# A change to a kernel

A Trainium2 kernel in raw Bass. Each change is traced through the code before it is run; then its result is given, and at the end why.

## The inputs

From the reference program:

~~~python
D_MODEL = 2048
BATCH = 1
SEQ = 256
DEPTH = 1
DEC_BATCH = 8
DEC_SEQ = 4
PAST_LEN = 2048
PAGE_SIZE = 128
D_MIX = D_MODEL
D_MLSTM = D_MIX // 2
N_HEADS = 4
HEAD_DIM = D_MLSTM // N_HEADS
D_CONV = D_MIX - D_MLSTM
CONV_WIDTH = 31
D_FF = 5632
CHUNK = 64
EPS = 1e-6
FFN_RES = 0.5
D_IN = 4 * D_MLSTM + 2 * D_CONV + 2 * N_HEADS
kernel_name = "hymba_mlstm_conformerconv_macaron_step"
_drawn_inputs = setup_inputs
def setup_inputs(seed: int = 0) -> dict:
    key = jax.random.key(seed)
    ks = iter(jax.random.split(key, 40))
    nrm = lambda shape, s: jax.random.normal(next(ks), shape, jnp.float32) * s
    gain = lambda shape: 1.0 + nrm(shape, 0.05)
    Lr = DEPTH
    b_f = jnp.broadcast_to(jnp.linspace(3.0, 6.0, N_HEADS, dtype=jnp.float32), (Lr, N_HEADS)) + nrm((Lr, N_HEADS), 0.01)
    return {
        "x_prompt": nrm((BATCH, SEQ, D_MODEL), 1.0),
        "x_sample": nrm((DEC_BATCH, DEC_SEQ, D_MODEL), 1.0),
        "state_mlstm_C": nrm((Lr, DEC_BATCH, N_HEADS, HEAD_DIM, HEAD_DIM), 0.1),
        "state_mlstm_n": nrm((Lr, DEC_BATCH, N_HEADS, HEAD_DIM), 0.1),
        "state_mlstm_m": nrm((Lr, DEC_BATCH, N_HEADS), 1.0),
        "state_conv": nrm((Lr, DEC_BATCH, CONV_WIDTH - 1, D_CONV), 0.5),
        "g_ffn1_pre": gain((Lr, D_MODEL)),
        "w_ffn1_gate": nrm((Lr, D_MODEL, D_FF), D_MODEL ** -0.5),
        "w_ffn1_up": nrm((Lr, D_MODEL, D_FF), D_MODEL ** -0.5),
        "w_ffn1_down": nrm((Lr, D_FF, D_MODEL), D_FF ** -0.5),
        "g_ffn1_post": gain((Lr, D_MODEL)),
        "g_mix_pre": gain((Lr, D_MODEL)),
        "w_in": nrm((Lr, D_MODEL, D_IN), D_MODEL ** -0.5),
        "b_igate": nrm((Lr, N_HEADS), 0.1),
        "b_fgate": b_f,
        "w_dw": nrm((Lr, CONV_WIDTH, D_CONV), CONV_WIDTH ** -0.5),
        "b_dw": nrm((Lr, D_CONV), 0.02),
        "g_conv_ln": gain((Lr, D_CONV)),
        "b_conv_ln": nrm((Lr, D_CONV), 0.02),
        "w_out": nrm((Lr, D_MIX, D_MODEL), D_MIX ** -0.5),
        "g_mix_post": gain((Lr, D_MODEL)),
        "g_ffn2_pre": gain((Lr, D_MODEL)),
        "w_ffn2_gate": nrm((Lr, D_MODEL, D_FF), D_MODEL ** -0.5),
        "w_ffn2_up": nrm((Lr, D_MODEL, D_FF), D_MODEL ** -0.5),
        "w_ffn2_down": nrm((Lr, D_FF, D_MODEL), D_FF ** -0.5),
        "g_ffn2_post": gain((Lr, D_MODEL)),
    }
def setup_inputs(seed=0):
    import zlib
    import numpy as np
    out = dict(_drawn_inputs(seed))
    spreads = {}
    factors = {'b_dw': 3.473, 'b_conv_ln': 7.614, 'g_ffn2_post': 3.455}
    for name, (base, spread) in spreads.items():
        noise = np.random.default_rng([zlib.crc32(name.encode()), seed]).standard_normal(out[name].shape)
        drawn = base * np.exp(spread * noise) if base else spread * noise
        out[name] = __import__('jax').numpy.asarray(drawn.astype(out[name].dtype))
    for name, factor in factors.items():
        out[name] = (out[name] * factor).astype(out[name].dtype)
    return out
~~~

## The kernel

This version passes the check below. Parts that the changes do not touch are left out, as marked.

~~~python
from contextlib import ExitStack
import concourse.bass as bass
import concourse.mybir as mybir
import numpy as np
F32 = mybir.dt.float32
F32R = mybir.dt.float32r
ALU = mybir.AluOpType
ACT = mybir.ActivationFunctionType
AX_X = mybir.AxisListType.X
P = 128
D_MODEL = 2048
D_FF = 5632
SEQ = 256
NB, NT = 8, 4
NS = NB * NT
TOK = SEQ + NS
H, DH = 4, 256
DC = DH // P
D_MLSTM = H * DH
D_CONV = D_MODEL - D_MLSTM
TAPS = 31
# ... lines 22 to 25 left out
CH = 8
# ... lines 27 to 35 left out
NEXT_SPLITS = {4: 5, 5: 8, 6: 10, 7: 12, 8: 14, 9: 15}
NEXT_LOW = {4: 7, 5: 9, 6: 11, 7: 13, 8: 15, 9: 16, 10: 16, 11: 16}
# ... lines 38 to 43 stand in the diff
DOWN_PIECES = [XC * n // CH for n in FF_HALVES]
FFN_PIECES = sum(UP_PIECES) + sum(DOWN_PIECES)
# ... lines 46 to 48 left out
OUT_P, OUT_T = EARLY_P + H * HEAD_TILES * XC // CH, EARLY_T + H * HEAD_TILES
# ... lines 50 to 57 left out
R_BM, R_EM, R_WI, R_GK, ROWS = 0, TOK, 2 * TOK, 2 * TOK + NS, 3 * TOK + NS
# ... lines 59 to 68 left out
GATE_M = 32
TAP_PAIRS = (4, 3, 3, 4)
TAPS_FROM = (13, 10, 10, 10)
LATE = (2, 0, 0, 3)
# ... lines 73 to 76 left out
Q_GROUP = 4
# ... lines 78 to 80 left out
        for n, kind in enumerate(("a0", "b0", "a1", "b1")):
            if (h, kind) != EARLY:
                kinds[CONV_AT[h] // 2 + n] = (h, kind)
        for n, kind in enumerate(("k0", "k1", "v0", "v1", "q0", "q1")):
            kinds[KEYS_AT[h] // 2 + n] = (h, kind)
        for n, kind in enumerate(("o0", "o1")):
            kinds[GATE_O_AT[h] // 2 + n] = (h, kind)
    return kinds
TILE_KINDS = tile_kinds()
def tile_of(h, kind):
    return EARLY_T if (h, kind) == EARLY else HEAD_T + TILE_KINDS.index((h, kind))
# ... lines 92 to 107 left out
        self.eng, self.sem, self.base, self.k, self.i, self.per = eng, sem, 0, 0, None, 0
# ... lines 109 to 117 left out
def hybrid_layer_kernel(nc, stream, x_in, vecs, gate_w, gate_vec, c_in, n_in, conv_in,
                        y_out, cp_out, np_out, cs_out, ns_out, m_out, conv_out):
    with ExitStack() as ctx:
        def sb(name, shape, dt=F32):
            return ctx.enter_context(nc.sbuf_tensor(name, shape, dt))
        def sem(name):
            return ctx.enter_context(nc.semaphore(name))
# ... lines 125 to 131 left out
        ident = sb("ident", [P, P])
# ... lines 133 to 141 left out
        scr = sb("scr", [P, 7, TOK])
        arena = [-(-nc.sbuf_base // 32) * 32]
        pad_bytes = -(-4 * PADT // 32) * 32
        def place(name, shape, dt=F32, where=None):
            t = nc.alloc_sbuf_tensor_at(name, shape, dt, offset=where if where is not None else arena[0])
            if where is None:
                arena[0] += -(-4 * int(np.prod(shape[1:])) // 32) * 32
            return t
# ... lines 150 to 156 stand in the diff
        y_at = arena[0]
        y = place("y", [P, XC, TOK])
# ... lines 159 to 163 left out
        qkvo = place("qkvo", [P, 4, DC, TOK])
        yc = place("yc", [P, CC, TOK])
        c_at = arena[0]
        C = place("C", [P, NB, DC, DH])
# ... lines 168 to 172 left out
        cpr = place("cpr", [P, DC, DH])
        bc = place("bc", [P, 2, ROWS])
        vtok = place("vtok", [P, 2, DH])
        k4 = place("k4", [P, DH], F32R)
        v4 = place("v4", [P, DH], F32R)
        vs = place("vs", [P, DH])
# ... lines 179 to 186 left out
        gwt_at = vm_at + 4 * 5 * TOK
# ... lines 188 to 194 stand in the diff
        prod_at = arena[0]
        prod = place("prod", [P, NT, NB, TAPS])
# ... lines 197 to 212 left out
        gv = place("gv", [H, 2 + NB])
# ... lines 214 to 219 stand in the diff
        kv4 = cpr[:, :, :].rearrange("p c e -> p (c e)").rearrange("p (a c m) -> p a c m", a=2, c=DC)
        psum = ctx.enter_context(nc.psum_tensor("bank", [P, 8, 512], F32))
        bank = [psum[:, i, :] for i in range(8)]
# ... lines 223 to 235 left out
        tile_evicted = sem("tile_evicted")
# ... lines 237 to 250 left out
        rows_stored, bc_landed = sem("rows_stored"), [sem(f"bc_landed{n}") for n in range(2)]
# ... lines 252 to 256 left out
        tr_done, dec_hi, dec_lo, vm_ready, tr_evicted = (sem("tr_done"), sem("dec_hi"), sem("dec_lo"),
                                                         sem("vm_ready"), sem("tr_evicted"))
        kv4_ready = sem("kv4_ready")
# ... lines 260 to 262 left out
        sc_done, st_ready, num_done, rden_ready, ro_ready = (sem("sc_done"), sem("st_ready"), sem("num_done"),
                                                             sem("rden_ready"), sem("ro_ready"))
        osig_ready, hm_ready, hm_hi, mix_ready, kg_ready = (
            sem("osig_ready"), sem("hm_ready"), sem("hm_hi"), sem("mix_ready"), sem("kg_ready"))
# ... lines 267 to 275 left out
                                                  sem("x_second"))
# ... lines 277 to 285 stand in the diff
            return vec[:, k:k + 1]
# ... lines 287 to 299 left out
        def conv_a(h, j):
            return scr[:, j if h == 0 else 0, :]
        def conv_b(h, j):
            return scr[:, 5 + j if h == 0 else 1, :]
# ... lines 304 to 362 left out
        def _(pe):
# ... lines 364 to 377 left out
            def project(T, g, tper, gper, i, between=None):
                tile_start(T, tper, i)
                for n in range(XC // CH):
                    piece_start(g + n, gper, i)
                    for j in range(CH):
                        k = n * CH + j
                        last = multiply(T, g + n, j, k, xh, xl, k == 0, k == XC - 1)
# ... lines 385 to 388 left out
            def project_first(T, g, x_from):
# ... lines 390 to 412 left out
                for k in range(1, XC):
# ... lines 414 to 430 left out
                    for t, n, j in blocks:
                        last = pe.matmul(out[t], whi[:, w[t], cols[t]], xl[:, k, :], start=False, stop=k == XC - 1)
                        if j == CH - 1:
                            last.then_inc(piece_done, 1)
            def keep_warm(n, out=bank[0]):
                for _ in range(n):
                    pe.matmul(out[:, 0:P], ones[:, :], ones[:, :], start=True, stop=True)
            def feature_sums():
                pe.matmul(bank[4][:, 0:TOK], ones[:, :], y[:, 0, :], start=True, stop=True).then_inc(norm_sum, 1)
            def token_sums(src, first, last, rest=0):
                for c, lo in enumerate(BLOCKS):
                    if rest and c == 1:
                        pe.wait_ge(sq_rest, rest)
                    mm = pe.matmul(bank[4][:, c:c + 1], src[:, lo:lo + P], ones[:, 0:1],
                                   start=first and c == 0, stop=last, skip_group_check=True)
                if last:
                    mm.then_inc(norm_sum, 1)
            def post_norm(stage, banks):
# ... lines 449 to 451 left out
                token_sums(sq[:, 1, :], False, True, stage + 1)
# ... lines 453 to 459 stand in the diff
                        mm = pe.transpose(bank[b][:, lo:lo + P], nfac[:, c:c + 1].broadcast_to([P, P]), ident[:, :])
                    mm.then_inc(norm_row, 1)
            def down(T, g, tiles, n_chunks, tper, gper, i, h_from, half):
                for f in range(tiles * n_chunks):
# ... lines 464 to 470 left out
                    last = multiply(T + t, g + f // CH, f % CH, k, hh, hl, k == 0 and not (kept and half),
                                    k == n_chunks - 1 and not (kept and half == 0), LAST_BANK if kept else None)
                    if f % CH == CH - 1:
                        last.then_inc(piece_done, 1)
            def ffn(g, T, h_from, x_from, sums):
                for half, n in enumerate(FF_HALVES):
# ... lines 477 to 506 left out
            def gate_parts():
# ... lines 508 to 511 left out
                for r in range(XC // Q_GROUP):
                    for j in range(Q_GROUP):
                        mm = pe.matmul(bank[7][GATE_M * j:GATE_M * (j + 1), 0:TOK], gwt[:, r * Q_GROUP + j, :],
                                       x[:, r * Q_GROUP + j, :], start=r == 0, stop=r == XC // Q_GROUP - 1,
                                       skip_group_check=True, tile_position=(0, GATE_M * j))
                mm.then_inc(gates_part, 1)
            def gate_sums():
                pe.wait_ge(sel_ready, 2)
                pe.wait_ge(gates_kept, 1)
                pe.matmul(bank[7][0:NS + H, 0:TOK], sel[:, :], scr[:, 4, :], start=True, stop=True).then_inc(gates_done, 1)
            def token_columns():
                pe.wait_ge(args_ready, 1)
                pe.wait_ge(rows_ready, 5)
                pe.wait_ge(tile_evicted, tile_of(0, "k1") + 1)
                turn8 = ident[0:NS + H, 0:2 * NS].rearrange("p (a m) -> p a m", m=NS)[:, :, 0:H]
                for t in range(3):
                    mm = pe.matmul(bank[7][:, 2 * H * t:2 * H * (t + 1)], both[:, t * P:(t + 1) * P], turn8,
                                   start=True, stop=True)
                mm.then_inc(colT_done, 1)
            def to_token_major(h):
                pe.wait_ge(kv4_ready, h + 1)
# ... lines 533 to 535 left out
                for j, src in enumerate((2, 1)):
                    for c in range(DC):
# ... lines 538 to 550 stand in the diff
                k, q = qkvo[:, 1, :, :], qkvo[:, 0, :, :]
                for lo, n, s, l in ((0, SEQ, 0, 0), (SEQ, P, P, P)):
# ... lines 553 to 555 left out
                for c in range(DC):
                    mm = pe.matmul(bank[7][:, SEQ + P:SEQ + P + NS], kv4[:, 0, c, :], q[:, c, SEQ:TOK],
                                   start=(c == 0), stop=(c == DC - 1))
                mm.then_inc(sc_done, 1)
            def query_memory(h):
# ... lines 561 to 565 left out
                for r in range(NB // Q_GROUP):
                    for c in range(DC):
                        for j in range(Q_GROUP):
                            mm = pe.matmul(bank[4][NS * j:NS * (j + 1), 0:DH], qw[:, c, r, :],
# ... lines 570 to 572 left out
                mm.then_inc(qc_done, 1)
            def denominators(h):
                pe.wait_ge(st_ready, h + 1)
                pe.wait_ge(sums_ready, h + 1)
                out = bank[7]
                pe.matmul(out[:, 0:P], ones[:, :], st[:, 0:P], start=True, stop=False, skip_group_check=True)
# ... lines 579 to 587 stand in the diff
                    pe.matmul(out[:, 0:SEQ], vtok[:, 0, cols], st[:, 0:SEQ], start=True, stop=False,
                              skip_group_check=True)
                    pe.matmul(out[:, P:SEQ], vtok[:, 1, cols], st[:, SEQ:SEQ + P], start=False, stop=True,
                              skip_group_check=True)
                    pe.matmul(out[:, SEQ:TOK], qct[:, cols], st[:, SEQ + P:SEQ + P + NS], start=False, stop=True,
                              skip_group_check=True).then_inc(num_done, 1)
            def update_memory(h, b):
# ... lines 595 to 599 left out
                out = bank[4 if b % 2 else 7]
                for c in range(DC):
# ... lines 602 to 628 stand in the diff
                pe.matmul(bank[4][:, 0:TOK], ones[:, :], ysum[:, :], start=True, stop=True).then_inc(ln_sum, 1)
            def ln_squares():
# ... lines 631 to 660 left out
            for p in range(MIX_FROM, MIX):
# ... lines 662 to 667 left out
                for j in range(CH):
                    k = p % 2 * CH + j
                    last = multiply(T, g, j, k, xh, xl, k == 0, k == XC - 1)
# ... lines 671 to 681 left out
            for n in range(4 * early):
# ... lines 683 to 689 left out
                last = multiply(OUT_T + q, OUT_P + p, j, k, mh, ml, k == 0, False)
                if j == CH - 1:
                    last.then_inc(piece_done, 1)
                between(MIX + p, j)
            for n in range(4 * CC):
# ... lines 695 to 700 left out
                last = multiply_conv(OUT_T + q, OUT_P + 3 + p, j, k, False)
                if j == CH - 1:
                    last.then_inc(piece_done, 1)
                between(MIX + 3 + p, j)
            piece_start(OUT_P + 7, 0, None)
            pe.wait_ge(mix_ready, 2 * H)
            for q in range(4):
                for n in range(DC):
                    last = multiply(OUT_T + q, OUT_P + 7, DC * q + n, early + n, mh, ml, False, n == DC - 1)
                if q < 3:
                    last.then_inc(out0_done, 1)
            last.then_inc(piece_done, 1)
            def out_half(T, g, lo, i):
                piece_start(g, 8, i)
                for j in range(CH):
                    if lo:
                        last = multiply_conv(T, g, j, j, j == CH - 1)
                    else:
                        last = multiply(T, g, j, j, mh, ml, j == 0, False)
                last.then_inc(piece_done, 1)
# ... lines 721 to 726 left out
            post_norm(1, (4, 5))
# ... lines 728 to 740 stand in the diff
                if g >= PIECES:
# ... lines 742 to 745 left out
                act.activation(whi[:, g % SLOTS, :], raw[:, g % SLOTS, :], ACT.Copy).then_inc(hi_ready, 1)
            def load_table(k, func):
                act.activation(warm[:, k:k + 1], ones[:, 0:1], func)
            def pre_root(k):
                act.wait_ge(norm_sum, k + 1)
                act.activation(scr[:, 6, :], bank[4][:, 0:TOK], ACT.Sqrt, scale=1.0 / D_MODEL, bias=eps[:, 0:1])\
# ... lines 752 to 756 left out
            def early_operands(pre, post):
                act.activation(scr[:, 0, :], x[:, 0, :], ACT.Copy, scale=gain(pre, 0)).then_inc(old_first, 1)
                act.activation(y[:, 1, :], y[:, 1, :], ACT.Copy, scale=gain(post, 1)).then_inc(y_second, 1)
            def x_operands(g, pre, stage, splits):
                n_new, n_x = (XC - 2) * stage, XC * (stage + 1)
                act.wait_ge(norm_row, 2 * stage + 2)
                act.activation(rpost[:, :], bank[5][:, 0:TOK], ACT.Copy).then_inc(rpost_ready, 1)
                for c in range(1, XC):
# ... lines 765 to 767 left out
                    if c == 1:
                        act.wait_ge(x_ready, n_x + 1)
                        act.activation(x[:, 0, :], bank[6][:, 0:TOK], ACT.Copy).then_inc(x_first, 1)
# ... lines 771 to 774 left out
                    act.activation(xh[:, c, :], x[:, c, :], ACT.Copy, scale=gain(pre, c)).then_inc(x_hi, 1)
# ... lines 776 to 779 left out
            def first_operands():
# ... lines 781 to 799 left out
                act.activation(whi[:, 1, HALF:PIECE], raw[:, 1, HALF:PIECE], ACT.Copy).then_inc(hi_ready, 1)
# ... lines 801 to 809 left out
            def ffn(g, T, f_from, sq_from, norm_at):
                for half, n in enumerate(FF_HALVES):
                    def gate_up(i, T, f, k, before, after):
                        for p in before:
                            split_hi(p, 8, i)
                        act.wait_ge(tile_evicted, at(T + 1, 4, i))
                        if i is not None or f >= 1:
                            act.wait_ge(gated, at(f, 2, i))
                        act.activation(scr[:, 2, :], scr[:, f % 2, :], ACT.Sigmoid).then_inc(sig_ready, 1)
# ... lines 819 to 821 left out
                        act.activation(hh[:, k, :], scr[:, 4, :], ACT.Copy).then_inc(h_hi, 1)
# ... lines 823 to 835 left out
                            gate_up(i, T + 2 * jj, f_from + jj, i * 2 + jj, (g4 + 3, g4 + 4), (g4 + 5, g4 + 6))
# ... lines 837 to 843 stand in the diff
                    if half == 0:
# ... lines 845 to 851 left out
            def last_squares(src):
                act.activation(sq[:, 1, 0:P], src[:, 0:P], ACT.Square).then_inc(sq_ready, 1)
                act.activation(sq[:, 1, P:TOK], src[:, P:TOK], ACT.Square).then_inc(sq_rest, 1)
            def down_body(g, T, tiles, n, per, i, half, sq_from, d0, norm_at):
                t = 0
                for p in range(per):
                    split_hi(g + p + LOOK, per, i)
                    if (p + 1) * CH >= (t + 1) * n:
                        if half == 1:
# ... lines 861 to 865 left out
                            if c < XC - 1:
                                act.wait_ge(tile_evicted, T + t + 1)
                                src = y[:, c, :]
                            else:
                                act.wait_ge(piece_done, g + per)
                                src = bank[LAST_BANK][:, 0:TOK]
                            act.wait_ge(ssq_added, SQ_BUFS + sq_from + c - 1)
                            if c < XC - 1:
                                act.activation(sq[:, c % 2, :], src, ACT.Square).then_inc(sq_ready, 1)
# ... lines 875 to 896 left out
            def gate_rows():
# ... lines 898 to 906 left out
                act.dma_start(row_copy[:, 0:R_GK], rows[:, :]).then_inc(rows_stored, 16)
                act.dma_start(row_copy[:, R_GK:ROWS], rowg[:, 0:TOK]).then_inc(rows_stored, 16)
            def conv_part(h, c):
                if h == 0 and c == 9:
                    act.wait_ge(tile_evicted, tile_of(0, "b1") + 1)
                    act.activation(scr[:, 2:4, :], scr[:, 5:7, :], ACT.Sigmoid).then_inc(sigb_ready, 2)
                if h and c in (4, 8):
                    j = int(c > 4)
                    act.wait_ge(tile_evicted, tile_of(h, f"b{j}") + 1)
                    act.wait_ge(u_ready, 2 * h + j)
                    act.activation(scr[:, 2, :], scr[:, 1, :], ACT.Sigmoid).then_inc(sigb_ready, 1)
# ... lines 918 to 920 left out
                    act.dma_start(upad[:, :, DEC_AT:UP_W], conv_in[h]).then_inc(hist_landed, 16)
# ... lines 922 to 927 stand in the diff
                if k == 6 and h:
# ... lines 929 to 934 left out
                if h == 0 and k == 6:
                    act.wait_ge(rows_stored, 32)
                    spread_rows(0)
                    spread_rows(1)
                if k == 9:
# ... lines 940 to 945 left out
                    act.activation(wt[:, 0:SEQ], bc[:, h % 2, R_BM:R_BM + SEQ], ACT.Exp, bias=col[:, 0, h:h + 1])
                    act.activation(wt[:, SEQ:SEQ + P], bc[:, h % 2, R_BM + P:R_BM + SEQ], ACT.Exp, bias=col[:, 2, h:h + 1])
# ... lines 948 to 950 left out
                if k == 8:
                    act.wait_ge(tile_evicted, tile_of(h, "v1") + 1)
                    for n in range(2):
                        last = act.activation(kv4[:, n, :, :].rearrange("p c (j t) -> p c j t", j=P // NS),
# ... lines 955 to 961 stand in the diff
                    if h:
                        act.wait_ge(qc_evicted, h)
# ... lines 964 to 980 stand in the diff
                    for b in range(4 * (k - 12), 4 * (k - 11)):
                        act.activation(vm[:, b, :], v4[:, :].bitcast(F32), ACT.Copy, scale=mask[:, b:b + 1])\
# ... lines 983 to 986 left out
            def gate_part(h, o):
                if o in (2, 4):
                    e = o // 2 - 1
                    act.wait_ge(tile_evicted, tile_of(h, f"o{e}") + 1)
# ... lines 991 to 994 left out
                    act.activation(qkvo[:, 3, e, :], scr[:, 3, :], ACT.Sigmoid).then_inc(osig_ready, 1)
                if o in ((7, 7) if h == H - 1 else (5, 7)):
                    for e in (0, 1) if h == H - 1 else ((o - 5) // 2,):
                        act.wait_ge(hm_ready, 2 * h + e + 1)
                        act.activation(mh[:, h * DC + e, :], bank[5 + e][:, 0:TOK], ACT.Copy).then_inc(hm_hi, 1)
            def ln_part(p):
                if p == MIX - 6:
# ... lines 1002 to 1007 left out
                    act.activation(scr[:, 0, :], yc[:, 7, :], ACT.Square).then_inc(ln_sq, 1)
                if p == MIX - 3:
                    act.wait_ge(ln_var, 1)
                    act.activation(scr[:, 2, :], scr[:, 1, :], ACT.Sqrt).then_inc(ln_sd, 1)
# ... lines 1012 to 1043 left out
            def out_squares(t, first, i):
                act.wait_ge(tile_evicted, at(OUT_T + t + 1, 4, i))
                act.wait_ge(ssq_added, at(SQ_BUFS + XC - 1 + t - 1, 4, i))
                if first:
                    act.wait_ge(mix_ready, 2 * H)
# ... lines 1049 to 1062 left out
            last = bank[(OUT_T + XC - 1) % 4][:, 0:TOK]
# ... lines 1064 to 1066 left out
            last_squares(last)
            act.activation(y[:, XC - 1, :], last, ACT.Copy).then_inc(tile_evicted, 1)
# ... lines 1069 to 1097 stand in the diff
            link = chain.link
            def split_lo(g, per=0, i=None):
# ... lines 1100 to 1104 left out
            def pre_factor(k):
                dve.wait_ge(norm_sd, k + 1)
                dve.reciprocal(rstd[:, :], scr[:, 6, :]).then_inc(rstd_ready, 1)
# ... lines 1108 to 1198 left out
            def evict_scaled(T, tper, i, out, k=None):
                src = bank[tile_bank(T)][:, 0:TOK]
# ... lines 1201 to 1244 left out
            def down_body(g, T, tiles, n, per, i, half, d0):
                t = 0
                for p in range(per):
                    split_lo(g + p + LOOK, per, i)
                    if (p + 1) * CH >= (t + 1) * n:
                        t += 1
                        if d0 + t == XC:
                            if half == 0:
                                dve.memset(mark[:, :], 0.0).then_inc(tile_evicted, 1)
# ... lines 1254 to 1256 left out
                        src = bank[(T + t - 1) % 4][:, 0:TOK]
                        if half == 0:
                            ins = dve.tensor_copy(out, src)
                        else:
                            ins = dve.tensor_tensor(out, src, out, ALU.add)
                        ins.then_inc(tile_evicted, 1)
            def evict(p):
                h, kind = TILE_KINDS[p // 2 - 1]
                T = HEAD_T + p // 2 - 1
                j = int(kind[1])
                src = bank[tile_bank(T)][:, 0:TOK]
                dve.wait_ge(piece_done, HEAD_P + p)
                if kind[0] == "a":
                    if h:
                        dve.wait_ge(u_ready, 2 if (h, j) == (1, 1) else 2 * h + j)
                    ins = dve.tensor_tensor(conv_a(h, j), src, rstd[:, :], ALU.mult)
                elif kind[0] == "b":
                    if h:
                        dve.wait_ge(sigb_ready, 2 * h + j)
                    ins = dve.tensor_tensor(conv_b(h, j), src, rstd[:, :], ALU.mult)
                elif kind[0] == "k":
# ... lines 1278 to 1283 stand in the diff
                else:
                    if 2 * h + j:
                        dve.wait_ge(osig_ready, 2 * h + j)
                    ins = dve.tensor_tensor(scr[:, 3, :], src, rstd[:, :], ALU.mult)
                ins.then_inc(tile_evicted, 1)
# ... lines 1289 to 1317 left out
            for k in range(2):
                last = dve.tensor_scalar(padded(igp, k), compact(raw_i, k), gv[:, 0:1], None, ALU.add)
# ... lines 1320 to 1325 left out
            for row in (lfm, lfb):
                for k in range(2):
                    last = dve.scalar_tensor_tensor(out=padded(row, k), in0=compact(g_f, k), scalar=0.0,
                                                    in1=compact(log_f, k), op0=ALU.min, op1=ALU.subtract)
            link(last)
            dve.wait_ge(tile_evicted, EARLY_T + 1)
# ... lines 1332 to 1354 left out
            def tap(h, j, k):
# ... lines 1356 to 1362 left out
                else:
                    dve.wait_ge(tap_chain, n - 1)
                    ins = dve.scalar_tensor_tensor(out=out, in0=up_prompt(j, SEQ, k), scalar=w, in1=acc,
# ... lines 1366 to 1371 stand in the diff
                        dve.wait_ge(red_ready, n)
                    windows = bass.AP(upad, j * UP_W + DEC_AT, [[2 * UP_W, P], [1, NT], [DEC_W, NB], [1, TAPS]])
                    taps = bass.AP(vec, V_TAP + n * TAPS, [[VEC, P], [0, NT], [0, NB], [1, TAPS]])
                    dve.tensor_tensor(prod[:, :, :, :], windows, taps, ALU.mult).then_inc(prod_ready, 1)
                    dve.wait_ge(prod_ready, n + 1)
                    y_dec = yc[:, n, SEQ:TOK].rearrange("p (b t) -> p t b", t=NT)
                    dve.tensor_reduce(y_dec, prod[:, :, :, :], AX_X, ALU.add).then_inc(red_ready, 1)
# ... lines 1379 to 1397 left out
            def head_part(h, k):
                late = LATE[h] > 0
                if k == 7 and h == 0:
                    dve.wait_ge(colT_done, 1)
# ... lines 1402 to 1407 stand in the diff
                        dve.scalar_tensor_tensor(out=v4[r:r + NS, :], in0=bank[7][r:r + NS, 0:DH],
# ... lines 1409 to 1411 left out
                    dve.tensor_tensor(k4[half, :], bank[7][half, DH:2 * DH], k4[half, :].bitcast(F32), ALU.subtract)\
                       .then_inc(dec_lo, 1)
                if k == 12:
                    dve.wait_ge(tile_evicted, tile_of(h, "q1") + 1)
                    dve.wait_ge(bc_landed[h % 2], 16 * (h // 2 + 1))
                    if h:
                        dve.wait_ge(num_done, 3 * h)
                    n, groups = Q_GROUP * NT, NB // Q_GROUP
                    w = bc[:, h % 2, R_WI:R_GK].rearrange("p (r i) -> p r i", r=groups).unsqueeze(1)
                    link(dve.tensor_tensor(bass.AP(qw, 0, [[DC * groups * NS, P], [groups * NS, DC], [NS + n, groups], [1, n]]),
                                           qkvo[:, 0, :, SEQ:TOK].rearrange("p c (r i) -> p c r i", r=groups),
                                           w.broadcast_to([P, DC, groups, n]), ALU.mult))
                    for r in range(groups):
                        old = n0[:, h, :, Q_GROUP * r:Q_GROUP * (r + 1)].unsqueeze(3).broadcast_to([P, DC, Q_GROUP, NT])
                        last = dve.tensor_tensor(qwn[:, :, n * r:n * (r + 1)].rearrange("p c (b t) -> p c b t", t=NT),
                                                 qw[:, :, r, n * r:n * (r + 1)].rearrange("p c (b t) -> p c b t", t=NT),
                                                 old, ALU.mult)
                    link(last)
                    dve.tensor_tensor(qwn[:, 0, :], qwn[:, 0, :], qwn[:, 1, :], ALU.add).then_inc(qw_ready, 1)
                if k == 13:
                    dve.wait_ge(sc_done, h + 1)
                    dve.wait_ge(w_ready, h + 1)
                    if h:
                        dve.wait_ge(num_done, 3 * h)
# ... lines 1436 to 1442 stand in the diff
                                      again[:, P:P + NS].rearrange("p (r j t) -> p r j t", j=Q_GROUP, t=NT),
                                      own, ALU.add).then_inc(st_ready, 1)
                    dve.tensor_tensor(scr[:, 4, P:SEQ], again[:, 0:P], st[:, P:SEQ], ALU.add)
                    dve.tensor_tensor(scr[:, 4, SEQ:TOK], again[:, P:P + NS], qwn[:, 0, :], ALU.add)\
                       .then_inc(sums_ready, 1)
                if k == (16 if late else 15):
                    dve.wait_ge(qc_done, h + 1)
                    dve.wait_ge(turn_ready, 2)
                    dve.scalar_tensor_tensor(out=qct[:, :], in0=bank[4][:, 0:DH], scalar=turn[:, 0:1], in1=vs[:, :],
# ... lines 1452 to 1454 left out
                if k == 14 and not late:
                    new_normaliser(h)
                if k == 15:
                    dve.wait_ge(num_done, 3 * h + 1)
                    den = bank[7][:, 0:TOK]
                    link(dve.scalar_tensor_tensor(out=scr[:, 4, :], in0=den, scalar=-1.0,
                                                  in1=bc[:, h % 2, R_EM:R_EM + TOK], op0=ALU.mult, op1=ALU.max))
                    dve.tensor_tensor(scr[:, 4, :], den, scr[:, 4, :], ALU.max).then_inc(den_ready, 1)
                    dve.wait_ge(den_ready, h + 1)
                    dve.reciprocal(scr[:, 4, :], scr[:, 4, :]).then_inc(rden_ready, 1)
                first = k - 16 - LATE[h]
                for b in ((0, 1, 2), (3, 4), (5, 6, 7))[first] if 0 <= first < 3 else ():
                    dve.wait_ge(cu_done, NB * h + b + 1)
                    src = bank[4 if b % 2 else 7][:, :]
# ... lines 1469 to 1474 left out
            def new_normaliser(h):
                dve.wait_ge(kg_ready, h + 1)
# ... lines 1477 to 1483 left out
            def gate_part(h, o):
                late = h == H - 1
# ... lines 1486 to 1496 left out
            def ln_part(p):
# ... lines 1498 to 1511 left out
                if p == MIX - 3:
                    dve.wait_ge(ln_sqsum, 1)
                    dve.wait_ge(sigb_ready, 2 * H)
                    dve.tensor_scalar(scr[:, 1, :], mean, 1.0 / D_CONV, EPS, ALU.mult, ALU.add).then_inc(ln_var, 1)
# ... lines 1516 to 1534 left out
            for p in range(MIX_FROM, MIX + 8):
# ... lines 1536 to 1543 left out
                if p >= MIX:
                    ln_part(p)
# ... lines 1546 to 1558 stand in the diff
                    if p >= 4:
                        dve.wait_ge(piece_done, at(OUT_P + p + 1, 8, i))
# ... lines 1561 to 1575 left out
        def _(pool):
# ... lines 1577 to 1676 left out
            for n, (cm, step) in enumerate(((1, 0), (-1, 1))):
                for r in range(NB // Q_GROUP):
                    for lo, hi, at0 in ((0, 3, NS), (3, 4, 12 - (NS + NT) * 3)):
                        last = pool.affine_select(out=turns[:, r, lo:hi, :], in_=turns[:, r, lo:hi, :],
# ... lines 1681 to 1683 left out
                last.then_inc(cap_ready if n else pool_chain, 1)
# ... lines 1685 to 1688 left out
            def conv_part(h, c):
                for j in ((0, 1) if c == 11 else ()) if h == 0 else {7 if h == 1 else 5: (0,), 9: (1,)}.get(c, ()):
# ... lines 1691 to 1695 left out
                    a, sig = qkvo[:, 3, 0, :] if (h, f"a{j}") == EARLY else conv_a(h, j), conv_sig(h, j)
# ... lines 1697 to 1705 left out
            def head_part(h, k):
                if k == 8:
# ... lines 1708 to 1711 left out
                    pool.tensor_tensor(wt[:, SEQ + P:SEQ + P + NS], bc[:, h % 2, R_BM + SEQ:R_BM + TOK], cap[:, :], ALU.add)\
                        .then_inc(cap_added, 1)
# ... lines 1714 to 1720 stand in the diff
                if k == 10:
                    pool.wait_ge(w_exp, h + 1)
# ... lines 1723 to 1725 left out
            def gate_part(h, o):
                if o in (3, 5):
# ... lines 1728 to 1730 left out
                    pool.tensor_tensor(qkvo[:, 3, e, :], qkvo[:, 3, e, :], scr[:, 4, :], ALU.mult).then_inc(ro_ready, 1)
# ... lines 1732 to 1767 left out
def _pieces(w, order):
    chunks = w.reshape(w.shape[0] // P, P, w.shape[1] // P, P)
    flat = np.array(order).reshape(-1, CH, 2)
# ... lines 1771 to 1786 left out
def kernel(**inputs):
# ... lines 1788 to 1799 left out
    late = [(q, k) for q in range(4) for k in range(DC * (H - 1), CH)]
# ... lines 1801 to 1843 left out
~~~

## The check

Each version is built for the chip and then run in the instruction-level simulator with its race detector on. The run must end, and the outputs must be finite and agree with the reference within bounds. A version can fail by a data race, a semaphore race, a deadlock, NaN or inf, wrong values, a read of memory that it has not written, or a refusal by the build. The simulator fills memory that was never written with NaN and refuses most reads of bytes that still belong to an earlier tile. The race detector takes semaphore waits and drains, with what follows from them, as order. Queue order serves between TensorE's matmuls and transposes, except in the row-tile case below; on another engine it does not order a compute instruction's write after an earlier compute instruction's read, whatever the distance. It also counts as data races, when nothing orders them, two engines on one PSUM bank and 32-partition quadrant, reads included; two matmuls from different row tiles of one tiling mode into one bank and quadrant; and two Pool instructions in which different Q7 cores both read or both write the same 16 partitions, the cores being counted from each operand's start partition. A wait on an engine's compute instruction covers its earlier compute instructions. Most reads of SBUF or PSUM bytes last written under another tensor's name are refused, padding included.

## Change 1, to the kernel above

~~~diff
--- before.py
+++ after.py
@@ -38,6 +38,7 @@
 LAST_GROUPS = ((0, 2), (2, 4), (4, 6), (6, 8), (8, 10), (10, 11))
 LAST_POOL = ((11, 12), (12, 14), (14, 16))
 LAST_BANK = 5
+LATE_BANK = (7, 6, 5, 7)
 BLOCKS = (0, P, TOK - P)
 FIRST = 5
 UP_PIECES = [2 * n * XC // CH for n in FF_HALVES]
@@ -150,7 +151,8 @@
         xl_at = arena[0]
         xl = place("xl", [P, XC, TOK], F32R)
         row_copy = nc.dram_tensor("row_copy", [H, ROWS], F32, kind="Internal").ap()
-        late = nc.dram_tensor("late", [H, P, 4, DH], F32, kind="Internal").ap()
+        turned_v = nc.dram_tensor("turned_v", [SEQ // NS, NS, DC, H, P // NS, NS], F32, kind="Internal").ap()
+        turned_k = nc.dram_tensor("turned_k", [SEQ // NS, NS, DC, H, P // NS, NS], F32, kind="Internal").ap()
         mix_at = arena[0]
         hh = place("hh", [P, FF_HALVES[0], TOK], F32R)
         hl = place("hl", [P, FF_HALVES[0], TOK], F32R)
@@ -188,7 +190,7 @@
         gwt = place("gwt", [P, XC, GATE_M], F32, gwt_at)
         assert gwt_at + 4 * XC * GATE_M <= vm_at + 4 * NB * DH
         vm = place("vm", [P, NB, DH], F32R)
-        late_kv = place("late_kv", [P, H, 4, DH], F32, xl_at)
+        late_kv = place("late_kv", [P, 2, 2, H * DH], F32, xl_at)
         late_c = place("late_c", [P, H, DC, DH], F32, vm_at)
         upad_at = arena[0]
         upad = place("upad", [P, 2, UP_W])
@@ -214,6 +216,10 @@
         mout = place("mout", [H, 1 + NB])
         assert arena[0] <= nc.sbuf_usable_end, (arena, nc.sbuf_usable_end)
         rowc, rowg = both[0:H, :], both[NS:NS + H, :]
+        def squares(h):
+            flat = prod[:, :, :, :].rearrange("p t b k -> p (t b k)") if h < H - 1 else bc[:, 0, :]
+            return flat[:, 0:DC * SEQ].rearrange("p (c s) -> p c s", c=DC)
+        key_squares = qkvo[:, 2, :, :].rearrange("p c t -> p (c t)")[:, 0:DC * SEQ].rearrange("p (c s) -> p c s", c=DC)
         ysum = rpost
         own = bass.AP(ident, 0, [[P, P], [Q_GROUP * NT, NB // Q_GROUP], [NS + NT, Q_GROUP], [1, NT]])
         qct = sq[:, :, :].rearrange("p a t -> p (a t)")[:, 0:DH]
@@ -277,9 +283,9 @@
         nn_ready = sem("nn_ready")
         cap_ready, cap_added = sem("cap_ready"), sem("cap_added")
         turn_ready, sums_ready = sem("turn_ready"), sem("sums_ready")
-        late_stored, late_landed = sem("late_stored"), sem("late_landed")
+        v_turned, v_stored, v_landed = sem("v_turned"), sem("v_stored"), sem("v_landed")
+        k_turned, k_stored, late_landed = sem("k_turned"), sem("k_stored"), sem("late_landed")
         late_done, late_copied = sem("late_done"), sem("late_copied")
-        turned, late_turned = sem("turned"), sem("late_turned")
         block = ctx.enter_context(nc.Block())
         def gain(name, c):
             k = GAINS.index(name) * XC + c
@@ -453,7 +459,7 @@
                 if stage < 2:
                     keep_warm(2)
                 else:
-                    key_turns(0)
+                    keep_warm(1)
                 pe.wait_ge(norm_fac, stage + 1)
                 for b in banks:
                     for c, lo in enumerate(BLOCKS):
@@ -538,13 +544,6 @@
                         mm = pe.transpose(bank[7][:, (2 * j + c) * P:(2 * j + c + 1) * P],
                                           kv4[:, src - 1, c, :], ident[:, :])
                 mm.then_inc(tr_done, 1)
-                if h:
-                    pe.wait_ge(mix_ready, 2 * h)
-                for t in range(2):
-                    for c in range(DC):
-                        mm = pe.transpose(bank[5][:, (2 * t + c) * P:(2 * t + c + 1) * P],
-                                          qkvo[:, 2, c, t * P:(t + 1) * P], ident[:, :])
-                mm.then_inc(tr_done, 1)
             def scores(h):
                 pe.wait_ge(tile_evicted, tile_of(h, "q1") + 1)
                 pe.wait_ge(dec_lo, h + 1)
@@ -579,9 +578,11 @@
                 pe.matmul(out[:, P:TOK], ones[:, :], scr[:, 4, P:TOK], start=False, stop=True, skip_group_check=True)\
                     .then_inc(num_done, 1)
             def attend(h):
-                pe.wait_ge(tr_evicted, h + 1)
+                pe.wait_ge(v_landed, 32 * (h + 1))
                 pe.wait_ge(sums_ready, h + 1)
                 pe.wait_ge(qc_evicted, h + 1)
+                if h:
+                    pe.wait_ge(mix_ready, 2 * h)
                 for e in range(DC):
                     out = bank[5 + e]
                     cols = slice(e * P, (e + 1) * P)
@@ -602,27 +603,18 @@
                     mm = pe.matmul(out[:, c * DH:(c + 1) * DH], k4[:, c * P:(c + 1) * P], vm[:, b, :],
                                    start=True, stop=True)
                 mm.then_inc(cu_done, 1)
-            def key_turns(h):
-                if h == 0:
-                    pe.wait_ge(late_landed, 16)
-                else:
-                    pe.wait_ge(late_turned, h)
-                for t in range(2):
-                    for c in range(DC):
-                        mm = pe.transpose(bank[6][:, (2 * t + c) * P:(2 * t + c + 1) * P],
-                                          late_kv[:, h, 2 + c, t * P:(t + 1) * P], ident[:, :])
-                mm.then_inc(turned, 1)
             def prompt_memory(h):
-                pe.wait_ge(late_turned, h + 1)
-                if h == 0:
+                pe.wait_ge(late_landed, 32)
+                if h == 2:
                     pe.wait_ge(rpost_ready, 3)
-                if h > 1:
-                    pe.wait_ge(late_copied, h - 1)
-                out = bank[(5, 7)[h % 2]]
+                if h == 3:
+                    pe.wait_ge(late_copied, 1)
+                out = bank[LATE_BANK[h]]
                 for c in range(DC):
                     for t in range(2):
-                        mm = pe.matmul(out[:, c * DH:(c + 1) * DH], late_kv[:, h, 2 + t, c * P:(c + 1) * P],
-                                       late_kv[:, h, t, :], start=(t == 0), stop=(t == 1))
+                        v = late_kv[:, 0, t, :].rearrange("p (c h e) -> p c h e", c=DC, h=H)[:, :, h, :]
+                        mm = pe.matmul(out[:, c * DH:(c + 1) * DH], late_kv[:, 1, t, (c * H + h) * P:(c * H + h + 1) * P],
+                                       v, start=(t == 0), stop=(t == 1))
                 mm.then_inc(late_done, 1)
             def ln_mean():
                 pe.wait_ge(ysum_added, 2 * H)
@@ -728,13 +720,8 @@
             keep_warm(5)
             ffn(FFN2_P, FFN2_T, sum(FF_HALVES), 2 * XC, 3)
             post_norm(2, (4, 5))
-            key_turns(1)
-            prompt_memory(0)
-            key_turns(2)
-            prompt_memory(1)
-            key_turns(3)
-            prompt_memory(2)
-            prompt_memory(3)
+            for h in range(H):
+                prompt_memory(h)
         @block.scalar
         def _(act):
             def split_hi(g, per=0, i=None):
@@ -837,7 +824,9 @@
                     T, g = T + 2 * n, g + UP_PIECES[half]
                     if half == 1 and norm_at == 4:
                         act.wait_ge(piece_done, g)
-                        act.dma_start(late_kv[:, :, :, :], late.rearrange("h p t e -> p h t e")).then_inc(late_landed, 16)
+                        for n, a in enumerate((turned_v, turned_k)):
+                            rows_of = a.rearrange("j b c h i a -> (j b) (c h i a)").rearrange("(p t) e -> p t e", p=P)
+                            act.dma_start(late_kv[:, n, :, :], rows_of).then_inc(late_landed, 16)
                     tiles = 4 if half == 0 else 8
                     per = tiles * n // CH
                     loops = XC // tiles
@@ -922,6 +911,11 @@
                 if c == (14 if h == 0 else 11):
                     act.wait_ge(u_ready, 2 * h + 2)
                     act.dma_start(conv_out[h], upad[:, :, SEQ:UP_W]).then_inc(conv_stored, 16)
+            def store_squares(a, h, src, stored):
+                for i in range(P // NS):
+                    act.dma_start(a[:, :, :, h, i, :].rearrange("j b c a -> b c j a"),
+                                  src[NS * i:NS * (i + 1), :, :].rearrange("b c (j a) -> b c j a", a=NS))\
+                       .then_inc(stored, 16)
             def spread_rows(h):
                 act.dma_start(bc[:, h % 2, :], row_copy[h:h + 1, :].broadcast_to([P, ROWS])).then_inc(bc_landed[h % 2], 16)
             def head_part(h, k):
@@ -955,7 +949,7 @@
                                               four(qkvo[:, 1 + n, :, SEQ:TOK]), ACT.Copy)
                     last.then_inc(kv4_ready, 1)
                 if k == 10:
-                    act.wait_ge(tr_done, 2 * h + 1)
+                    act.wait_ge(tr_done, h + 1)
                     if h:
                         act.wait_ge(cu_done, NB * h)
                     act.wait_ge(turn_ready, 2)
@@ -964,17 +958,19 @@
                     act.activation(vs[:, :], bank[7][:, 0:DH], ACT.Copy, scale=turn[:, 1:2])
                     act.activation(v4[:, :], bank[7][:, 0:DH], ACT.Copy, scale=col[:, 5, h:h + 1])
                     act.activation(k4[:, :], bank[7][:, DH:2 * DH], ACT.Copy).then_inc(dec_hi, 1)
-                if k == 11:
-                    act.wait_ge(tr_done, 2 * h + 2)
+                if k == 10:
+                    act.wait_ge(v_turned, h + 1)
+                    store_squares(turned_v, h, squares(h), v_stored)
+                if k == 12:
+                    act.wait_ge(v_stored, 64 * (h + 1))
                     if h:
-                        act.wait_ge(late_stored, 32 * h)
-                    act.activation(vtok[:, :, :].rearrange("p t e -> p (t e)"), bank[5][:, :], ACT.Copy)\
-                       .then_inc(tr_evicted, 1)
-                if k == 12:
-                    act.wait_ge(tr_evicted, h + 1)
-                    act.dma_start(late[h][:, 0:2, :], vtok[:, :, :]).then_inc(late_stored, 16)
-                    act.wait_ge(kg_ready, h + 1)
-                    act.dma_start(late[h][:, 2:4, :], scr[:, 5:7, 0:SEQ]).then_inc(late_stored, 16)
+                        act.wait_ge(num_done, 3 * h)
+                    for t in range(2):
+                        half = turned_v[4 * t:4 * t + 4, :, :, h, :, :].rearrange("j b c i a -> (j b) c (i a)")
+                        act.dma_start(vtok[:, t, :].rearrange("p (c e) -> p c e", c=DC), half).then_inc(v_landed, 16)
+                if k == 19:
+                    act.wait_ge(k_turned, h + 1)
+                    store_squares(turned_k, h, key_squares, k_stored)
                 if k in (12, 13):
                     act.wait_ge(dec_lo, h + 1)
                     act.wait_ge(mask_ready, 1)
@@ -1069,29 +1065,20 @@
             post_root(3, 1.0)
             x_operands(FFN2_P, "g_ffn2_pre", 1, NEXT_SPLITS)
             act.wait_ge(cs_stored, 16 * H)
-            act.wait_ge(late_stored, 32 * H)
+            act.wait_ge(v_stored, 64 * H)
+            act.wait_ge(k_stored, 64 * H)
             ffn(FFN2_P, FFN2_T, sum(FF_HALVES), 2 * (XC - 1), 4)
             post_root(5, 4.0)
-            def keep_turned(h):
-                act.wait_ge(turned, h + 1)
-                act.activation(late_kv[:, h, 2:4, :].rearrange("p t e -> p (t e)"), bank[6][:, :], ACT.Copy)\
-                   .then_inc(late_turned, 1)
             def store_memory(h):
                 act.wait_ge(late_done, h + 1)
-                act.activation(late_c[:, h, :, :].rearrange("p c e -> p (c e)"), bank[(5, 7)[h % 2]][:, :], ACT.Copy)\
+                act.activation(late_c[:, h, :, :].rearrange("p c e -> p (c e)"), bank[LATE_BANK[h]][:, :], ACT.Copy)\
                    .then_inc(late_copied, 1)
                 act.wait_ge(late_copied, h + 1)
                 act.dma_start(cp_out[h], late_c[:, h, :, :]).then_inc(cp_stored, 16)
-            keep_turned(0)
             act.wait_ge(norm_row, 6)
             act.activation(rpost[:, :], bank[5][:, 0:TOK], ACT.Copy).then_inc(rpost_ready, 1)
-            keep_turned(1)
-            store_memory(0)
-            keep_turned(2)
-            store_memory(1)
-            keep_turned(3)
-            store_memory(2)
-            store_memory(3)
+            for h in range(H):
+                store_memory(h)
         @block.vector
         def _(dve):
             chain = Chain(dve, dve_chain)
@@ -1278,6 +1265,8 @@
                     ins = dve.scalar_tensor_tensor(out=qkvo[:, 1, j, :], in0=src, scalar=DH ** -0.5, in1=rstd[:, :],
                                                    op0=ALU.mult, op1=ALU.mult)
                 elif kind[0] == "v":
+                    if h:
+                        dve.wait_ge(k_stored, 64 * h)
                     ins = dve.tensor_tensor(qkvo[:, 2, j, :], src, rstd[:, :], ALU.mult)
                 elif kind[0] == "q":
                     ins = dve.tensor_tensor(qkvo[:, 0, j, :], src, rstd[:, :], ALU.mult)
@@ -1366,6 +1355,7 @@
                                                    op0=ALU.mult, op1=ALU.add)
                 ins.then_inc(tap_chain, 1)
             def conv_decode(h):
+                dve.wait_ge(v_stored, 64 * min(h + 1, H - 1))
                 for j in range(2):
                     n = 2 * h + j
                     if n:
@@ -1402,6 +1392,21 @@
                     dve.tensor_copy(col[:, :, :].rearrange("p k h -> p (k h)"), bank[7][:, 0:6 * H])\
                        .then_inc(col_ready, 1)
                     dve.wait_ge(col_ready, 1)
+                if k == 8:
+                    if h == 0:
+                        dve.wait_ge(rows_stored, 32)
+                    else:
+                        dve.wait_ge(v_stored, 64 * h)
+                    dve.wait_ge(tile_evicted, tile_of(h, "v1") + 1)
+                    for c in range(DC):
+                        last = dve.transpose(out=squares(h)[:, c, :], in_=qkvo[:, 2, c, 0:SEQ])
+                    last.then_inc(v_turned, 1)
+                if k == 18:
+                    dve.wait_ge(kg_ready, h + 1)
+                    dve.wait_ge(kv4_ready, h + 1)
+                    for c in range(DC):
+                        last = dve.transpose(out=key_squares[:, c, :], in_=scr[:, 5 + c, 0:SEQ])
+                    last.then_inc(k_turned, 1)
                 if k == 11:
                     dve.wait_ge(dec_hi, h + 1)
                     for r in (NS, 3 * NS):
@@ -1436,7 +1441,6 @@
                         dve.wait_ge(ro_ready, 2 * h)
                     n = SEQ + P
                     dve.tensor_tensor(st[:, 0:n], bank[7][:, 0:n], wt[:, 0:n], ALU.mult)
-                    dve.wait_ge(tr_evicted, h + 1)
                     again = bank[5][:, 0:P + NS]
                     link(dve.tensor_tensor(again, bank[7][:, SEQ:n + NS], wt[:, SEQ:n + NS], ALU.mult))
                     dve.tensor_tensor(st[:, n:n + NS].rearrange("p (r j t) -> p r j t", j=Q_GROUP, t=NT),
@@ -1546,13 +1550,13 @@
                 split_lo(HEAD_P + p + LOOK)
             def out_evict(t, i):
                 dve.tensor_copy(y[:, at(t, 4, i), :], bank[(OUT_T + t) % 4][:, 0:TOK]).then_inc(tile_evicted, 1)
+            dve.wait_ge(v_stored, 64 * H)
             for t in range(4):
                 if t < 3:
                     dve.wait_ge(out0_done, t + 1)
                 else:
                     dve.wait_ge(piece_done, OUT_P + 8)
                 out_evict(t, None)
-            dve.wait_ge(late_stored, 32 * H)
             with dve.Fori(1, XC // 4 - 1) as i:
                 for p in range(8):
                     split_lo(OUT_P + p + LOOK, 8, i)
@@ -1714,7 +1718,7 @@
                     pool.wait_ge(tile_evicted, tile_of(h, "k1") + 1)
                     if h:
                         pool.wait_ge(nn_ready, h)
-                        pool.wait_ge(late_stored, 32 * h)
+                        pool.wait_ge(k_turned, h)
                     for c in range(DC):
                         last = pool.tensor_tensor(scr[:, 5 + c, :], qkvo[:, 1, c, :], bc[:, h % 2, R_GK:R_GK + TOK], ALU.mult)
                     last.then_inc(kg_ready, 1)
~~~

### Trace

1. Hunks in order.
 - `LATE_BANK` added.
 - DRAM `late` becomes `turned_v` and `turned_k`; `late_kv` is reshaped at `xl_at`.
 - `squares(h)` lives in `prod` (h<3) or `bc[:,0]` (h=3); `key_squares` lives in `qkvo[:,2]`.
 - Semaphores `v_turned, v_stored, v_landed, k_turned, k_stored` replace `late_stored`, `turned`, `late_turned`.
 - PE: stage 2 uses `keep_warm(1)`; the bank 5 transposes and `key_turns` go; `attend` waits on `v_landed` and `mix_ready`; `prompt_memory` is rebuilt.
 - ACT: `store_squares`, loads of `vtok` and `late_kv`, new end waits.
 - DVE: waits in `evict` and `conv_decode`, transposes at k=8 and k=18, `tr_evicted` wait dropped, `v_stored` wait before `out_evict`, `late_stored` wait dropped.
 - Pool: waits `k_turned`.

2. Index map. The Trainium skill's VectorE page says the transpose yields independent 32×32 blocks. So `squares[32i+b, c, 32j+a]` holds v at feature 128c+32i+a, token 32j+b. The store writes `a[j,b,c,h,i,a]`. The load of `4t:4t+4` puts token 128t+32j'+b on partitions and (c, i a) along the row, which is the old `vtok` layout. `late_kv` splits tokens as 2p+t for k and v alike, so the sum over tokens is unchanged. The v view `[:, :, h, :]` gives 2×128=256 columns; the k slice `(c*H+h)*P` is head h, chunk c. The values are right.

3. Sizes. `prod` has 4·8·31=992 ≥ 512 floats, `bc` has 896, and `qkvo[:,2]` has 576. `late_kv` stays at 16 KiB. The store pattern has four dims on the common shape (32,2,8,32); on the DRAM side b (stride 1024) and c (512) merge. The Trainium skill does not state a limit on dims that this breaks.

4. Semaphore counts. `v_stored` rises by 4·16=64 a head, and ACT waits 64(h+1) at k=12 before the next head's stores. `v_landed` rises by 32 a head; head h+1's loads come after `num_done` 3(h+1), which follows PE's wait. For `k_stored`, head h+1's stores need `k_turned` h+2, which follows DVE's v eviction with its wait for 64(h+1). No wait can be met by a later head's increments.

5. Does DVE's k=8 wait on itself? `evict` uses `TILE_KINDS[p//2-1]`, so v1 (n=3) is evicted at k=8 and q1 at k=12. The existing k=12 wait on q1 shows that eviction precedes `head_part`. The call sites of `conv_decode` are left out; its wait for 64·min(h+1,3) needs, for h < 3, head h's k=8 earlier in DVE's order, which cannot be read here.

6. DVE overwriting `prod` at k=8 after the last `tensor_reduce` read: the wait for `tile_evicted` of v1 is met by DVE's own later eviction and so covers the reduce. The DMA read of the previous squares is covered by `v_stored` 64h. `bc[:,0]` at h=3: its head 2 readers are covered by `kg_ready` and `w_ready`, and DVE's own k=15 by `den_ready`.

7. `key_squares` at k=18 overwrites v. DVE's k=8 read is covered by `num_done` (through `st_ready`), and ACT's decode read by `kv4_ready` h+1. Pool rewriting `scr[:,5:7]` waits `k_turned` h, after DVE's reads. Those close.

8. Bank 5 in DVE at k=13, `again`, without `tr_evicted`. The old wait hung on PE's `mix_ready` 2h, so the mixing of head h-1 already preceded this point, and ACT's `hm_hi` reads come before that mixing. PE's writes are covered by `num_done` 3h, and `attend` waits `sums_ready`.

9. End banks. Heads 0 to 3 use 7, 6, 5, 7; bank 5 waits `rpost_ready` 3 and the second use of 7 waits `late_copied` 1. Stage 2's `keep_warm(1)` writes bank 0 after PE waited `sq_rest`, which follows ACT's wait on the tile 14 eviction; tile 15 is in `LAST_BANK`. It closes.

10. Removed wait: `late_stored, 32 * H` on DVE before the loop. What does DVE write there? `y[:, at(t, 4, i), :]`, columns 0 to 3 first, then 4 and on in the `Fori`. The only replacement is `dve.wait_ge(v_stored, 64 * H)`. The new DMA reader of head 3 that outlives its head is the `key_squares` store, issued by ACT at k=19 on `qkvo[:,2]` and counted in `k_stored`.

11. Does anything on DVE wait for `k_stored` 256? `evict` waits 64h, at most 192. ACT waits 64·H only after `x_operands`, past the output stage. So a DVE write over `qkvo[:,2]` in the output stage is unordered with head 3's key store.

12. Do `y` and `qkvo` share bytes? `y_at = arena[0]` is kept just before `y`, and lines 159 to 163 between `y` and `qkvo` are left out. `y` is 16·288·4=18432 bytes; `qkvo` plus `yc` is 9216+9216=18432, exactly as much. `y` is not needed while the mixer runs, and SBUF is crowded with `x`, `xh`, `xl`, `hh`, `hl` and the weight slots, so a rewind to `y_at` is likely, but it is not printed. If so, `key_squares` starts at float 1152=4·288: `y[:,4,:]` and `y[:,5,0:224]`, the first columns that the loop writes.

13. Weighing. Data layout, counts, banks and the other reuse points close. The open place is head 3's key store against DVE's `y[:,4]` and `y[:,5]` writes, with no `k_stored` wait on DVE. It depends on the unseen placement; the matching sizes and the misfit of the `v_stored` wait there make it probable. The forecast is a data race between that DMA read and the DVE eviction; if `y` lies apart, a pass is expected, the riskiest access then being the `key_squares` write, closed by `dve.wait_ge(kv4_ready, h + 1)`.

Verdict before the run: it fails with a data race (chance of passing: 47 in 100).

### Result

The version deadlocked.

~~~text
DeadlockException: Deadlock detected!
simulate(): machine quiescent with 19 timeline(s) still parked — deadlock:
  core 0 I-10640: parked on SemWait { wait: SyncWait { sync_type: semaphore, id: 136, ant_name: Some("tile_evicted"), wait_mode: sem_ge_imm, wait_value: Some(289), wait_reg: None }, receive_overhead_ns: 4 }
  core 0 I-12932: parked on SemWait { wait: SyncWait { sync_type: semaphore, id: 130, ant_name: Some("hi_ready"), wait_mode: sem_ge_imm, wait_value: Some(621), wait_reg: None }, receive_overhead_ns: 7 }
  core 0 I-13775: parked on SemWait { wait: SyncWait { sync_type: semaphore, id: 130, ant_name: Some("hi_ready"), wait_mode: sem_ge_imm, wait_value: Some(622), wait_reg: None }, receive_overhead_ns: 35 }
[cut]
~~~

## Trying a fix

The printed part of the message shows one wait for `tile_evicted` 289 and two for `hi_ready` 621 and 622; the rest is cut. In ACT's `ffn`, the new line `for n, a in enumerate((turned_v, turned_k)):` rebinds `n`, the chunk count of this half. It is 1 afterwards, so `per = tiles * n // CH` gives 1 instead of 20 (for a half of 20 chunks, likely). ACT then likely splits one piece and waits for the first down tile, 289. DVE evicts that tile only at p=2, since 3·8 ≥ 20, and before that its `split_lo` needs `hi_ready` 621, which ACT never reaches. The repair must keep `n` intact; renaming the new loop's variable does so at the source. No other printed loop of the change rebinds a name used later.

~~~diff
--- before.py
+++ after.py
@@ -825,7 +825,7 @@
                     if half == 1 and norm_at == 4:
                         act.wait_ge(piece_done, g)
-                        for n, a in enumerate((turned_v, turned_k)):
+                        for part, a in enumerate((turned_v, turned_k)):
                             rows_of = a.rearrange("j b c h i a -> (j b) (c h i a)").rearrange("(p t) e -> p t e", p=P)
-                            act.dma_start(late_kv[:, n, :, :], rows_of).then_inc(late_landed, 16)
+                            act.dma_start(late_kv[:, part, :, :], rows_of).then_inc(late_landed, 16)
                     tiles = 4 if half == 0 else 8
                     per = tiles * n // CH
~~~

With `n` kept, ACT's splits and squares in the last down half again match PE and DVE, and both loads still raise `late_landed` to 32. The patch adds no wait and no space. The remaining risk is what the deadlock hid: the end of the kernel with `prompt_memory`. The `v_stored` wait before `out_evict` fits `bc` lying under the first columns of `y`, with `qkvo` elsewhere, so a pass is favoured. Chance of passing: 77 in 100.

The patched version passed the check.

The pass confirms that keeping `n` intact removes the deadlock; the patched version was not run on a chip. The patch cures the fault and gives up nothing: both `late_kv` loads stay as the change meant them. The 20 chunks, the size of ACT's lookahead and the place of `bc` under `y` were guesses at left-out lines, and the pass does not settle them. No hunk of the change was tested alone.

## Why change 1 failed

The deciding rule is Python scoping, visible in the code: a `for` target is an ordinary local of the enclosing function and keeps its last value after the loop. Before the change a single `act.dma_start` stood there and bound no name. A chip would hang too: the wrong trip count is built into ACT's program and does not depend on the simulator's timing, and the Trainium skill's page on hangs names unsatisfiable semaphore waits as a cause.

The trace in hindsight. No step visited the place. Step 1 lists the loads of `late_kv`, and step 2 checks their index map, but the names bound by the new loop's header were never followed downward. The printed context was enough: `for half, n in enumerate(FF_HALVES):` above, `T, g = T + 2 * n, g + UP_PIECES[half]` just before, `per = tiles * n // CH` just after. Step 4 counted only `v_stored`, `v_landed` and `k_stored`, so the conclusion in step 13 that the counts close is false: it did not cover `hi_ready`. Its forecast of a data race named the wrong failure as well.

The race of steps 10 to 13 rested on a guess in step 12 that `y` and `qkvo` share bytes; equal sizes of 18432 bytes do not show it. The patched version adds no wait for `k_stored` on DVE before those writes and passed with the race detector on, so the forecast race was not one the detector reports. Which unshared bytes or order spared it is not printed.

To carry over. When a change adds a Python loop to a function, check that each name it binds is not read again afterwards with its earlier meaning, above all where that name sets a trip count that another engine's waits rely on.
